# A change to a kernel

A Trainium2 kernel in raw Bass. Each change is traced through the code before it is run; then its result is given, and at the end why.

## The inputs

From the reference program:

~~~python
D_MODEL = 1024
BATCH = 1
SEQ = 512
DEPTH = 1
SSM_EXPAND = 2
D_INNER = SSM_EXPAND * D_MODEL
SSM_HEAD_DIM = 64
SSM_HEADS = D_INNER // SSM_HEAD_DIM
SSM_GROUPS = 8
SSM_HPG = SSM_HEADS // SSM_GROUPS
SSM_STATE = 128
SSM_CONV = 4
SSM_CHUNK = 128
SSM_XBC = D_INNER + 2 * SSM_GROUPS * SSM_STATE
ATT_HEAD_DIM = 64
ATT_HEADS = D_MODEL // ATT_HEAD_DIM
ATT_KV_GROUPS = 4
ATT_HPG = ATT_HEADS // ATT_KV_GROUPS
D_ATT = ATT_HEADS * ATT_HEAD_DIM
CMP_LEN = 32
CMP_STRIDE = 16
CMP_HIDDEN = 256
SEL_BLOCK = 64
SEL_TOPK = 16
WINDOW = 512
Q_BLOCK = 128
ROPE_THETA = 500000.0
ROPE_DIM = ATT_HEAD_DIM // 4
MLP_HIDDEN = 4 * D_MODEL
NORM_EPS = 1e-6
NEG = -1e30
BIG = 1e30
SPLIT_SIZES = (D_INNER, SSM_XBC, SSM_HEADS, D_ATT, 6 * ATT_KV_GROUPS * ATT_HEAD_DIM, 3 * ATT_HEADS, 2 * D_MODEL)
SPLIT_POINTS = tuple(int(v) for v in np.cumsum(SPLIT_SIZES)[:-1])
IN_COLS = sum(SPLIT_SIZES)
kernel_name = 'hybrid_ssd_nsa_gated_block'
~~~

The reference program's inputs, by name, type and shape:

~~~text
x: float32 [1, 512, 1024]
positions: int32 [1, 512]
g_norm_mix: float32 [1, 1024]
w_in: float32 [1, 1024, 10832]
conv_w: float32 [1, 4, 4096]
conv_b: float32 [1, 4096]
dt_bias: float32 [1, 32]
a_log: float32 [1, 32]
d_skip: float32 [1, 32]
g_ssm_norm: float32 [1, 2048]
w_ssm_branch: float32 [1, 2048, 1024]
cmp_pe_k: float32 [1, 32, 64]
cmp_pe_v: float32 [1, 32, 64]
w_cmp_k1: float32 [1, 2048, 256]
w_cmp_k2: float32 [1, 256, 64]
w_cmp_v1: float32 [1, 2048, 256]
w_cmp_v2: float32 [1, 256, 64]
w_attn_branch: float32 [1, 1024, 1024]
w_o: float32 [1, 1024, 1024]
g_norm_mlp: float32 [1, 1024]
w_up: float32 [1, 1024, 4096]
w_down: float32 [1, 4096, 1024]
g_norm_final: float32 [1024]
~~~

## The kernel

This version passes the check below. Parts that the changes do not touch are left out, as marked.

~~~python
from contextlib import ExitStack
import numpy as np
import concourse.bass as bass
from concourse import mybir
F32 = mybir.dt.float32
F32R = mybir.dt.float32r
BF16 = mybir.dt.bfloat16
I32 = mybir.dt.int32
ALU = mybir.AluOpType
ACT = mybir.ActivationFunctionType
AX = mybir.AxisListType
P = 128
S = 512
D = 1024
KT = D // P
NC = S // P
D_INNER = 2048
HEADS = 32
GROUPS = 8
HPG = HEADS // GROUPS
N_STATE = 128
XBC = D_INNER + 2 * GROUPS * N_STATE
CONV = 4
HD = 64
A_HEADS = 16
KVG = 4
R = A_HEADS // KVG
CMP = (S - 32) // 16 + 1
CMP_HID = 256
HIDDEN = 4 * D
EPS = 1e-6
NEG = -1e30
C_Z = 0
C_XS = D_INNER
C_B = C_XS + D_INNER
C_C = C_B + GROUPS * N_STATE
C_DT = C_XS + XBC
C_Q = C_DT + HEADS
C_KV = C_Q + A_HEADS * HD
C_AG = C_KV + 6 * KVG * HD
C_MIX = C_AG + 3 * A_HEADS
U_SMALL = 0
U_KV = 2
U_Q = U_KV + 12
U_SSM = U_Q + 8
U_MIX = U_SSM + 6 * GROUPS
U_WO = U_MIX + 40
U_MLP = U_WO + 8
UNITS = U_MLP + 64
K_ID, K_TRI, K_STRI, K_PERM, K_CB, K_CM, K_F = 0, 128, 256, 384, 512, 640, 768
K_HALF = 770
K_N = 770 + 128
MAGIC = 12582912.0
ROOT_SEED = 1597463007.0
TWO_PI = 2 * np.pi
PI_A = 6.28125
PI_B = float(np.float32(np.round((TWO_PI - PI_A) * 2**20) / 2**20))
PI_C = float(TWO_PI - PI_A - PI_B)
SIN_MAX = 3.1415925
def shape_constants():
# ... lines 61 to 80 left out
    c[1, K_HALF + HD:K_HALF + P] = 1.0
    return c
class Steps:
    def __init__(self, eng, sem):
        self.eng, self.sem, self.n, self.base = eng, sem, 0, 0
    def __call__(self, ins):
        ins.then_inc(self.sem, 1)
        self.n += 1
    def wait(self):
        self.eng.wait_ge(self.sem, self.base + self.n)
    def loop(self, it, per):
        self.before, self.per = self.n, per
        self.base, self.n = self.before + it * per, 0
    def end(self, rounds):
        assert self.n == self.per, (self.n, self.per)
        self.base, self.n = 0, self.before + rounds * self.per
def build(nc, a, out):
    ctx = ExitStack()
    with ctx:
        sem_names = {}
        def sem(name):
            return ctx.enter_context(nc.semaphore(name))
        at = [16512]
        def sb(name, shape, dt=F32, offset=None):
            size = 4 if dt in (F32, F32R, I32) else 2
            nbytes = (int(np.prod(shape[1:])) * size + 31) // 32 * 32
            where = at[0] if offset is None else offset
            if offset is None:
                at[0] += nbytes
            assert where + nbytes <= 229344, (name, where + nbytes)
            return nc.alloc_sbuf_tensor_at(name, list(shape), dt, offset=where)
        cst = sb("cst", [P, K_N])
        ident = cst[:, K_ID:K_ID + P]
# ... lines 114 to 245 left out
        V_CW, V_CB, V_GMIX, V_GSSM, V_GMLP, V_PE, V_D = 0, 128, 160, 168, 184, 192, 224
        bank = [ctx.enter_context(nc.psum_tensor(f"bank{i}", [P, 512], F32)) for i in range(8)]
# ... lines 248 to 306 left out
        cs_ready = sem("cs_ready")
        cs_read = sem("cs_read")
        cs_centred = sem("cs_centred")
        cs_exp = sem("cs_exp")
        cp_ready = sem("cp_ready")
        s_ready = sem("s_ready")
        max_ready = sem("max_ready")
        exp_ready = sem("exp_ready")
        prob_ready = sem("prob_ready")
        prob_turned = sem("prob_turned")
        over_sum_ready = sem("over_sum_ready")
        pT_act = sem("pT_act")
        pT_dve = sem("pT_dve")
        pv_done = sem("pv_done")
        o_done = sem("o_done")
        vcd_zeroed = sem("vcd_zeroed")
        ohi_ready = sem("ohi_ready")
# ... lines 324 to 358 left out
        yms_done = sem("yms_done")
        root_steps = sem("root_steps")
        yrs_spread = sem("yrs_spread")
        yrs_ready = sem("yrs_ready")
        yn_ready = sem("yn_ready")
        yhi_ready = sem("yhi_ready")
        ylo_ready = sem("ylo_ready")
        ssm_steps = sem("ssm_steps")
        mix_sig = sem("mix_sig")
        mix_sum = sem("mix_sum")
        mix_part = sem("mix_part")
        mhi_ready = sem("mhi_ready")
        mlo_ready = sem("mlo_ready")
        x1_loaded = sem("x1_loaded")
        gfin_loaded = sem("gfin_loaded")
        x1_ready = sem("x1_ready")
        n2_sumsq = [sem(f"n2_sumsq{i}") for i in range(2)]
        n2_pre = [sem(f"n2_pre{i}") for i in range(2)]
        n2_rms = [sem(f"n2_rms{i}") for i in range(2)]
        n2_rstd = [sem(f"n2_rstd{i}") for i in range(2)]
        sum_done = sem("sum_done")
        xn2_first = sem("xn2_first")
        xn2_ready = sem("xn2_ready")
        xn2_turned = sem("xn2_turned")
        h2hi_ready = sem("h2hi_ready")
        h2lo_ready = sem("h2lo_ready")
        relu_ready = sem("relu_ready")
        uf_ready = sem("uf_ready")
        uhi_ready = sem("uhi_ready")
        ulo_ready = sem("ulo_ready")
        down_added = sem("down_added")
        xg_ready = sem("xg_ready")
        out_first = sem("out_first")
        out_ready = sem("out_ready")
        out_stored = sem("out_stored")
        w_in = a["w_in"][0]
        def columns(weight, row0, col, width=P):
            return weight[row0:row0 + D, bass.ds(col, width)].rearrange("(k p) n -> p k n", p=P)
        def h_bank(k):
            return bank[(0, 1, 3, 4, 5, 6, 7, 2)[k]]
        def h2_bank(k):
            return bank[(2, 3, 0, 1, 4, 5, 6, 7)[k]]
        PAIRS = 2 * NC * KVG * 2
        def pair(n):
            return n // 32, NC - 1 - n // 8 % 4, n // 2 % 4, n % 2
        def width(n):
            return (pair(n)[1] + 1) * P
        def narrow(n):
            return width(n) <= 256
        score_place, scored, score_free = [], [], []
        ring, held, count = 2, [0] * 4, 0
        for n in range(PAIRS):
            banks = [ring % 4] if narrow(n) else [ring % 4, (ring + 1) % 4]
            ring += len(banks)
            score_place.append([(banks[0], r2 * width(n)) if narrow(n) else (banks[r2], 0) for r2 in range(2)])
            score_free.append([held[b] for b in banks])
            for k, b in enumerate(banks):
                held[b] = 2 * n + 2 if narrow(n) else 2 * n + 1 + k
            count += len(banks)
            scored.append([count, count] if narrow(n) else [count - 1, count])
        ahead, issued = [], 0
        for n in range(-1, PAIRS):
            now = []
            while issued < PAIRS and issued <= n + (3 if narrow(issued) else 2):
                now.append(issued)
                issued += 1
            ahead.append(now)
        def q_bank(u):
            return bank[u % 2 if u < 6 else u]
        def q_turned_bank(u):
            return bank[6 + u % 2]
        def cmp_bank(rr, pp):
            return bank[7] if rr and pp else bank[4 + pp]
        def cmp_rows(c):
            return c // NC, NC - 1 - c % NC
        def cmp_pair(c):
            return 8 * c - 2 if c else 1
        turn_no, cmp_no, copied = [], [], []
        act_copies = dve_copies = 0
        for n in range(PAIRS):
            if len(cmp_no) < 8 and n == cmp_pair(len(cmp_no)):
                cmp_no.append(len(copied))
                act_copies += 1
                copied.append((pT_act, act_copies))
            mine = []
            for by_act in ((n % 2 == 0,) if narrow(n) else (True, False)):
                mine.append(len(copied))
                if by_act:
                    act_copies += 1
                    copied.append((pT_act, act_copies))
                else:
                    dve_copies += 1
                    copied.append((pT_dve, dve_copies))
            turn_no.append(mine)
        def turned_bank(k):
            return bank[4 + k % 2]
        WO_ORDER = (0, 1, 2, 3)
        DOWN_ORDER = (2, 3, 0, 1)
        def wait_sum(eng, n, sums, done):
            if n < NC - 1:
                eng.wait_ge(sum_done, sums + (n + 1))
            else:
                eng.wait_ge(unit_done, done)
        block = ctx.enter_context(nc.Block())
        @block.sync
        def _(sp):
            sp.dma_start(cst[:], a["consts"]).then_inc(const_loaded, 16)
            for c in range(NC):
                sp.dma_start(x_sb[:, c, :], a["x"][0, c * P:(c + 1) * P, :]).then_inc(x_loaded[c], 16)
            sp.dma_start(rows1[:], a["conv_w"][0].rearrange("k (t p) -> (k t) p", p=P)).then_inc(rows_loaded, 16)
            at_row = 0
            for name in ("conv_b", "g_norm_mix", "g_ssm_norm", "g_norm_mlp"):
                n = a[name].shape[1] // P
                sp.dma_start(rows2[at_row:at_row + n, :],
                             a[name][0].rearrange("(t p) -> t p", p=P)).then_inc(rows_loaded, 16)
                at_row += n
            for name in ("cmp_pe_k", "cmp_pe_v"):
                sp.dma_start(rows2[at_row:at_row + 16, :],
                             a[name][0].rearrange("(j e) d -> j (e d)", e=2)).then_inc(rows_loaded, 16)
                at_row += 16
            with nc.allow_non_contiguous_dma(reason="a few small vectors"):
# ... lines 480 to 483 left out
            def load(u, slot, source):
                if not (isinstance(u, int) and u < 2):
                    sp.wait_ge(wlo_ready, u - 1)
                dst = raw[slot][:].rearrange("p (k n) -> p k n", k=source.shape[1])
                sp.dma_start(dst, source).then_inc(raw_loaded[slot], 16)
# ... lines 489 to 520 left out
            def rows(weight, row, half):
                return weight[bass.ds(row, 2 * P), half * 512:(half + 1) * 512].rearrange("(k p) n -> p k n", p=P)
            for j in range(8):
                load(U_WO + j, j % 2, rows(a["w_o"][0], (j % 4) * 2 * P, j // 4))
# ... lines 525 to 538 left out
        def loaded(u):
            return 16 * (u // 2 + 1)
        KV_LANDED = loaded(U_Q - 1)
        SSM_LANDED = KV_LANDED + 128 + 16
        MIX_LANDED = SSM_LANDED + 16 * 3 * GROUPS
        WO_LANDED = MIX_LANDED + 16 * 20
        MLP_LANDED = WO_LANDED + 16 * 4
        Z_READ = U_Q // 2 + 1
        @block.gpsimd
        def _(pool):
# ... lines 549 to 551 left out
            def low(slot):
                nc.gpsimd.tensor_tensor(wlo[slot][:], raw[slot][:], whi[slot][:].bitcast(F32),
                                        ALU.subtract).then_inc(wlo_ready, 1)
# ... lines 555 to 559 left out
            low(0)
            for n in range(PAIRS):
                rr, i, g, br = pair(n)
                pool.wait_ge(over_sum_ready, n + 1)
# ... lines 564 to 577 left out
        def _(act):
            def split(u, slot, landed):
                act.wait_ge(raw_loaded[slot], landed)
                if not (isinstance(u, int) and u < 2):
                    act.wait_ge(unit_done, u - 1)
                nc.scalar.activation(whi[slot][:], raw[slot][:], ACT.Copy).then_inc(whi_ready, 1)
# ... lines 584 to 654 left out
            def high_q(u):
                act.wait_ge(q_ready, u + 1)
                for e in range(2):
                    rows = slice(e * HD, (e + 1) * HD)
                    nc.scalar.activation(q_hl[rows, 2 * u + e, :], vtmp[rows, u % 2, :], ACT.Copy).then_inc(qhi_ready, 1)
            def q_split(u):
                act.wait_ge(unit_done, U_Q + u + 1)
                act.wait_ge(raw_loaded[u % 2], KV_LANDED + 32 * (u // 2 + 2) if u < 6 else KV_LANDED + 128 + 16)
                nc.scalar.activation(whi[u % 2][:], raw[u % 2][:], ACT.Copy).then_inc(whi_ready, 1)
            def q_plain(u):
                act.wait_ge(unit_done, U_Q + u + 1)
                if u >= 4:
                    act.wait_ge(cs_ready, u // 2 - 1)
                    act.wait_ge(q_swapped, u - 3)
                nc.scalar.activation(q_s[:, u % 4, 0:S], q_bank(u)[:], ACT.Copy,
                                     scale=float(HD) ** -0.5).then_inc(q_copied, 1)
            for u in range(6):
                q_split(u)
                q_plain(u)
                if u:
                    high_q(u - 1)
            def cmp_exp(c):
                act.wait_ge(cs_centred, c + 1)
                rr, i = cmp_rows(c)
                nc.scalar.activation(cs[:, rr, :, i], cs[:, rr, :, i], ACT.Exp).then_inc(cs_exp, 1)
            def exp(n, r2):
                at_step = 2 * n + r2
                act.wait_ge(max_ready, scored[n][r2])
                if at_step == 5:
                    act.wait_ge(q_cos_ready, 8)
                if at_step >= 6:
                    act.wait_ge(prob_turned, turn_no[n - 3][r2 if not narrow(n - 3) else 0] + 1)
                b, off = score_place[n][r2]
                nc.scalar.activation(prob[at_step % 6][:, 0:width(n)], bank[b][:, off:off + width(n)], ACT.Exp,
                                     bias=nmax[:, at_step % 8:at_step % 8 + 1],
                                     accum_out=esum[:, at_step % 8:at_step % 8 + 1]).then_inc(exp_ready, 1)
            def high_out(a):
                rr, i, g, _ = pair(2 * a)
                act.wait_ge(o_done, a + 1)
                nc.scalar.activation(o_hi[:, rr + 2 * g, i * P:(i + 1) * P],
                                     bank[6 + a % 2][:, 0:P], ACT.Copy).then_inc(ohi_ready, 1)
            def copy_cmp(c):
                act.wait_ge(prob_turned, cmp_no[c] + 1)
                if c >= NC:
                    act.wait_ge(o_done, 4 * (c - NC) + 4)
                nc.scalar.activation(pcT[cmp_rows(c)[1]][:].rearrange("p t k -> p (t k)"),
                                     turned_bank(cmp_no[c])[:, 0:256], ACT.Copy).then_inc(pT_act, 1)
            def copy_turned(n):
                rr = pair(n)[0]
                if narrow(n):
                    if n % 2:
                        return
                    to = pT[rr][:, 2 * (n % 2):2 * (n % 2) + 2, 0:width(n)]
                else:
                    to = pT[rr][:, 2 * (n % 2), 0:width(n)]
                act.wait_ge(prob_turned, turn_no[n][0] + 1)
                if n >= 2:
                    act.wait_ge(pv_done, n - 1)
                src = turned_bank(turn_no[n][0])
                if narrow(n):
                    src = src[:, 0:2 * width(n)].rearrange("p (r k) -> p r k", r=2)
                else:
                    src = src[:, 0:width(n)]
                nc.scalar.activation(to, src, ACT.Copy).then_inc(pT_act, 1)
            for m in ahead[0]:
                for r2 in range(2):
                    exp(m, r2)
                if m == 0:
                    high_q(5)
            q_split(6)
            q_plain(6)
            cmp_exp(0)
            high_q(6)
            q_plain(7)
            q_split(7)
            for n in range(PAIRS):
                for m in ahead[n + 1]:
                    if not narrow(m):
                        exp(m, 0)
                        exp(m, 1)
                for c in range(8):
                    if cmp_pair(c) == n:
                        copy_cmp(c)
                copy_turned(n)
                for m in ahead[n + 1]:
                    if narrow(m):
                        exp(m, 0)
                        exp(m, 1)
                if n % 8 == 2 and n < 58:
                    cmp_exp(n // 8 + 1)
                if n % 2 == 1 and n >= 3:
                    high_out((n - 3) // 2)
                if n == 2:
                    high_q(7)
            high_out(PAIRS // 2 - 1)
            def split_next(landed, done, slot):
                act.wait_ge(unit_done, done)
                act.wait_ge(raw_loaded[slot], landed)
                nc.scalar.activation(whi[slot][:], raw[slot][:], ACT.Copy).then_inc(whi_ready, 1)
            def high_y(g):
                for j in range(2):
                    act.wait_ge(yn_ready, g * 2 + (j + 1))
                    nc.scalar.activation(y_hi[:, bass.ds(g * 2 + j, 1), :], yt[:, j:j + 1, :], ACT.Copy).then_inc(yhi_ready, 1)
            def squares(g):
                for j in range(2):
                    act.wait_ge(y_gated, g * 2 + (j + 1))
                    nc.scalar.activation(sq[:, j, :], yt[:, j, :], ACT.Square).then_inc(ysq_ready, 1)
            def group(g, first):
                def arrive(j):
                    split_next(g * 48 + (SSM_LANDED + 16 * (j // 2 + 1)), g * 6 + (U_SSM + j + 1), j % 2)
                def tile_of(j):
                    return g * 2 + j if j < 2 else g + (16 if j == 2 else 24)
                def conv_first(j):
                    nc.scalar.activation(grp[:, j, :], bank[j % 2][:], ACT.Identity,
                                         scale=vt[:, bass.ds(tile_of(j) + (V_CW + 3 * 32), 1)],
                                         bias=vt[:, bass.ds(tile_of(j) + V_CB, 1)]).then_inc(conv_begun, 1)
                def half_tanh(j):
                    act.wait_ge(conv_summed, g * 4 + (j + 1))
                    if j >= 2:
                        act.wait_ge(conv_ready, g * 4 + (j - 1))
                    elif not first:
                        act.wait_ge(*((mdec_ready, g * 4) if j else (st_done, g)))
                    nc.scalar.activation(half_tanhs[j % 2], grp[:, j, :], ACT.Tanh).then_inc(conv_tanh, 1)
                def gate_tanh(j):
                    nc.scalar.activation(grp[:, 4 + j, :], bank[j][:], ACT.Tanh, scale=0.5).then_inc(z_tanh, 1)
                def seg_exp(c):
                    act.wait_ge(seg_summed, g * 4 + (c + 1))
                    fall = mdec[:, c].rearrange("p h l -> p (h l)")
                    nc.scalar.activation(fall, bank[6 + c % 2][:], ACT.Relu, scale=-1.0).then_inc(dec_read, 1)
                    act.wait_ge(dec_read, g * 4 + (c + 1))
                    nc.scalar.activation(fall, fall, ACT.Exp, scale=-1.0).then_inc(dec_exp, 1)
                arrive(0)
                if not first:
                    act.wait_ge(ssm_steps, g * 8 - 4)
# ... lines 789 to 829 left out
            def square2(i, half, n, c):
                m = NC * half + n
                if m >= 2:
                    act.wait_ge(n2_sumsq[i], m - 1)
                nc.scalar.activation(junk2[:, m % 2, :], x1[:, c, half * 512:half * 512 + 512],
                                     ACT.Square, accum_out=stat2[:, i, 8 * half + c:8 * half + c + 1]).then_inc(n2_sumsq[i], 1)
            def root_table(i):
                nc.scalar.activation(stat2[:, i, 20:21], eps_col[:, 0:1], ACT.Sqrt)
            def second_half(i, order, ready, count, src, sem_to):
                def scale(n):
                    c = order[n]
                    act.wait_ge(n2_rstd[i], n + 1)
                    nc.scalar.activation(xn2[:, c, 0:512], src[:, c, 0:512], ACT.Copy,
                                         scale=stat2[:, i, 12 + c:13 + c]).then_inc(sem_to, 1)
# ... lines 844 to 853 left out
            def split_wo(j):
                split_next(WO_LANDED + 16 * (j // 2 + 1), U_WO + j + 1, j % 2)
# ... lines 856 to 870 left out
                def split_mlp(j):
                    split_next(q * 128 + (MLP_LANDED + 16 * (j // 2 + 1)), q * 16 + (U_MLP + j + 1), j % 2)
# ... lines 873 to 892 left out
        def _(dve):
            step = Steps(dve, dve_steps)
            V = nc.vector
# ... lines 896 to 960 left out
            def blocks(i):
                if i == 0:
                    V.memset(hid[:], 0.0).then_inc(hid_zeroed, 1)
                    V.memset(kc[:], 0.0).then_inc(hid_zeroed, 1)
                else:
                    dve.wait_ge(hid_summed, 1)
                for jj in range(16):
                    V.tensor_scalar(blk[:, jj, 0:KVG * CMP].rearrange("p (g k) -> p g k", g=KVG),
                                    kcx[:, i, :, 2 * jj:2 * jj + 16 * (CMP - 1) + 1:16],
                                    vt[:, V_PE + 16 * i + jj:V_PE + 16 * i + jj + 1], None,
                                    ALU.add).then_inc(blk_ready, 1)
            for j in range(12):
                u = U_KV + j
                kind, pp = divmod(j, 2)
                if kind < 2:
                    dve.wait_ge(unit_done, u + 1)
                    for e in range(2):
# ... lines 978 to 982 left out
                        else:
                            ins.then_inc(unit_read[u % 2], 1)
                elif kind in (2, 4):
                    b = kind // 4
                    dve.wait_ge(unit_done, u + 1)
# ... lines 988 to 1040 left out
            V.memset(vcd[:], 0.0).then_inc(vcd_zeroed, 1)
            dve.wait_ge(vcd_zeroed, 1)
            for m in range(4):
                rows, two = slice(32 * m, 32 * m + 32), m // 2 * 2
                V.tensor_copy(vcd[rows, two:two + 2, m % 2 * HD:(m % 2 + 1) * HD],
                              bank[3][rows, two * HD:(two + 2) * HD].rearrange("p (g d) -> p g d", g=2)).then_inc(kvc_ready, 1)
            step.wait()
            for n, b in enumerate((1, 0)):
                for e in range(2):
                    rows = slice(e * HD, (e + 1) * HD)
                    dve.wait_ge(kkhi_ready, 4 * n + 2 * e + 2)
                    for to in (e, 1 - e):
                        V.tensor_tensor(kk[b][1][to * HD:(to + 1) * HD, e:KVG:2, :], kT[rows, b, :, :],
                                        kk[b][0][rows, e:KVG:2, :].bitcast(F32), ALU.subtract).then_inc(kklo_ready, 1)
            def cos_q(u):
                dve.wait_ge(q_copied, u + 1)
                if u >= 2:
                    dve.wait_ge(qlo_ready, 2 * u - 2)
                V.scalar_tensor_tensor(vtmp[:, u % 2, :], q_bank(u)[:], float(HD) ** -0.5, ropeC[:],
                                       ALU.mult, ALU.mult).then_inc(q_cos_ready, 1)
            def rope_q(u):
                dve.wait_ge(q_swapped, u + 1)
                if u:
                    dve.wait_ge(q_ready, u)
                roped = vtmp[:, u % 2, :]
                step(V.tensor_tensor(rtmp[:], q_turned_bank(u)[:], ropeS[:], ALU.mult))
                dve.wait_ge(q_cos_ready, u + 1)
                step.wait()
                V.tensor_tensor(roped, roped, rtmp[:], ALU.add).then_inc(q_ready, 1)
            def low_q(u):
                for e in range(2):
                    rows = slice(e * HD, (e + 1) * HD)
                    dve.wait_ge(qhi_ready, 2 * u + e + 1)
                    V.tensor_tensor(q_hl[(1 - e) * HD:(2 - e) * HD, 2 * u + e, :], vtmp[rows, u % 2, :],
                                    q_hl[rows, 2 * u + e, :].bitcast(F32), ALU.subtract).then_inc(qlo_ready, 1)
            def cmp_read(rr, pp):
                dve.wait_ge(cs_ready, rr * 2 + (pp + 1))
                for e in range(2):
                    V.tensor_tensor(cs[:, rr, e, :, 2 * pp:2 * pp + 2],
                                    cmp_bank(rr, pp)[:].rearrange("p (i h e k) -> p i h e k", i=NC, e=2, k=32)[:, :, :, e],
                                    cbias[:].unsqueeze(2).to_broadcast([P, NC, 2, 32]),
                                    ALU.add).then_inc(cs_read, 1)
            def cmp_centre(c):
                rr, i = cmp_rows(c)
                if c:
                    dve.wait_ge(prob_turned, cmp_no[c - 1] + 1)
                else:
                    dve.wait_ge(cs_read, 4)
                if c == NC:
                    dve.wait_ge(cs_read, 8)
                step(V.tensor_reduce(cst8[:, 3, :].rearrange("p (e h) -> p e h", e=2), cs[:, rr, :, i], AX.X, ALU.max))
                step.wait()
                V.tensor_tensor(cs[:, rr, :, i], cs[:, rr, :, i],
                                cst8[:, 3, :].rearrange("p (e h) -> p e h", e=2).unsqueeze(3).to_broadcast([P, 2, 4, 32]),
                                ALU.subtract).then_inc(cs_centred, 1)
            def cmp_probs(c):
                rr, i = cmp_rows(c)
                dve.wait_ge(cs_exp, c + 1)
                now = cs[:, rr, :, i]
                step(V.tensor_reduce(cst8[:, 0, :].rearrange("p (e h) -> p e h", e=2), now, AX.X, ALU.add))
                step.wait()
                step(V.tensor_tensor(now, now, cmask[:, i, :].unsqueeze(1).unsqueeze(1).to_broadcast([P, 2, 4, 32]),
                                     ALU.mult))
                step(V.reciprocal(cst8[:, 1, :], cst8[:, 0, :]))
                step.wait()
                gates = gate[:, i, 0:16].rearrange("p (m e r) -> p e m r", m=2, e=2)[:, :, :, 2 * rr:2 * rr + 2]
                step(V.tensor_tensor(cst8[:, 2, :].rearrange("p (e m r) -> p e m r", e=2, m=2),
                                     cst8[:, 1, :].rearrange("p (e m r) -> p e m r", e=2, m=2), gates, ALU.mult))
                step.wait()
                V.tensor_tensor(now, now, cst8[:, 2, :].rearrange("p (e h) -> p e h", e=2).unsqueeze(3).to_broadcast([P, 2, 4, 32]),
                                ALU.mult).then_inc(cp_ready, 1)
            def row_max(n):
                w, at_step = width(n), 2 * n % 8
                b, off = score_place[n][0]
                dve.wait_ge(s_ready, scored[n][0])
                if narrow(n):
                    V.tensor_reduce(nmax[:, at_step:at_step + 2], bank[b][:, 0:2 * w].rearrange("p (r k) -> p r k", r=2),
                                    AX.X, ALU.max, negate=True).then_inc(max_ready, 1)
                else:
                    V.tensor_reduce(nmax[:, at_step:at_step + 1], bank[b][:, 0:w], AX.X, ALU.max,
                                    negate=True).then_inc(max_ready, 1)
                    dve.wait_ge(s_ready, scored[n][1])
                    V.tensor_reduce(nmax[:, at_step + 1:at_step + 2], bank[score_place[n][1][0]][:, 0:w], AX.X, ALU.max,
                                    negate=True).then_inc(max_ready, 1)
            def over_sum(n):
                dve.wait_ge(exp_ready, 2 * n + 2)
                if n >= 4:
                    dve.wait_ge(prob_ready, 2 * n - 6)
                at_step = 2 * n % 8
                V.reciprocal(rsum[:, at_step:at_step + 2], esum[:, at_step:at_step + 2]).then_inc(over_sum_ready, 1)
            def copy_turned(n):
                rr, w = pair(n)[0], width(n)
                if narrow(n) and n % 2 == 0:
                    return
                dve.wait_ge(prob_turned, turn_no[n][-1] + 1)
                if n >= 2:
                    dve.wait_ge(pv_done, n - 1)
                src = turned_bank(turn_no[n][-1])
                if narrow(n):
                    V.tensor_copy(pT[rr][:, 2 * (n % 2):2 * (n % 2) + 2, 0:w],
                                  src[:, 0:2 * w].rearrange("p (r k) -> p r k", r=2)).then_inc(pT_dve, 1)
                else:
                    V.tensor_copy(pT[rr][:, 2 * (n % 2) + 1, 0:w], src[:, 0:w]).then_inc(pT_dve, 1)
            def low_out(a):
                rr, i, g, _ = pair(2 * a)
                dve.wait_ge(ohi_ready, a + 1)
                where = (slice(None), rr + 2 * g, slice(i * P, (i + 1) * P))
                V.tensor_tensor(o_lo[where], bank[6 + a % 2][:, 0:P], o_hi[where].bitcast(F32),
                                ALU.subtract).then_inc(olo_ready, 1)
            for u in range(6):
                if u >= 2:
                    low_q(u - 2)
                cos_q(u)
                if u:
                    rope_q(u - 1)
                if u in (2, 4):
                    cmp_read(0, u // 2 - 1)
            for m in ahead[0]:
                row_max(m)
            low_q(4)
            rope_q(5)
            over_sum(0)
            cmp_read(1, 0)
            low_q(5)
            cos_q(6)
            cmp_centre(0)
            rope_q(6)
            low_q(6)
            cos_q(7)
            for n in range(PAIRS):
                for m in ahead[n + 1]:
                    row_max(m)
                if n + 1 < PAIRS:
                    over_sum(n + 1)
                if n == 0:
                    cmp_probs(0)
                copy_turned(n)
                if n % 2 == 1 and n >= 3:
                    low_out((n - 3) // 2)
                if n == 1:
                    rope_q(7)
                if n == 2:
                    cmp_read(1, 1)
                if n == 3:
                    low_q(7)
                if n % 8 == 1 and n < 57:
                    cmp_centre(n // 8 + 1)
                if n % 8 == 3 and n < 59:
                    cmp_probs(n // 8 + 1)
            low_out(PAIRS // 2 - 1)
            def norm_root(g, sums=5):
                mean, part, corr = (bank[sums][:, i * NC:(i + 1) * NC] for i in range(3))
                dve.wait_ge(yms_done, g + 1)
                root_step = Steps(dve, root_steps)
                root_step.base = g * 10
                root_step(V.tensor_scalar(mean, mean, EPS, None, ALU.add))
                root_step.wait()
                root_step(V.tensor_scalar(root[:].bitcast(I32), mean.bitcast(I32), -0.5, ROOT_SEED, ALU.mult, ALU.add))
                for again in range(3):
                    root_step.wait()
                    root_step(V.tensor_tensor(part, mean, root[:], ALU.mult))
                    root_step.wait()
                    root_step(V.scalar_tensor_tensor(corr, part, -0.5, root[:], ALU.mult, ALU.mult))
                    root_step.wait()
                    ins = V.scalar_tensor_tensor(root[:], corr, 1.5, root[:], ALU.add, ALU.mult)
                    if again < 2:
                        root_step(ins)
                    else:
                        ins.then_inc(yrs_ready, 1)
                assert root_step.n == 10
            def normed_y(g, spread=5):
                dve.wait_ge(y_gated, g * 2 + 2)
                dve.wait_ge(yrs_spread, g + 1)
                for j in range(2):
                    V.scalar_tensor_tensor(yt[:, j, :], yt[:, j, :], vt[:, bass.ds(g * 2 + (V_GSSM + j), 1)], bank[spread][:],
                                           ALU.mult, ALU.mult).then_inc(yn_ready, 1)
            def sum_squares(g):
                dve.wait_ge(ysq_ready, g * 2 + 2)
                V.tensor_tensor(sq[:, 0, :], sq[:, 0, :], sq[:, 1, :], ALU.add).then_inc(sq_summed, 1)
            def low_y(g):
                for j in range(2):
                    where = bass.ds(g * 2 + j, 1)
                    dve.wait_ge(yhi_ready, g * 2 + (j + 1))
                    dve.wait_ge(yn_ready, g * 2 + (j + 1))
                    V.tensor_tensor(y_lo[:, where, :], yt[:, j:j + 1, :], y_hi[:, where, :].bitcast(F32),
                                    ALU.subtract).then_inc(ylo_ready, 1)
            steps = Steps(dve, ssm_steps)
            dve.wait_ge(decay_split, 4)
            def gated(g):
                for j in range(2):
                    dve.wait_ge(eo_ready, g * 2 + (j + 1))
                    dve.wait_ge(yo_done, g * 2 + (j + 1))
                    steps(V.tensor_tensor(eo[:, j, :], bank[4 + j][:, P:S], eo[:, j, :], ALU.mult))
                    steps.wait()
                    steps(V.tensor_tensor(yt[:, j, P:S], yt[:, j, P:S], eo[:, j, :], ALU.add))
                    dve.wait_ge(unit_read[j], g + Z_READ)
                    steps.wait()
                    V.scalar_tensor_tensor(yt[:, j, :], yt[:, j, :], 0.5, grp[:, 4 + j, :],
                                           ALU.mult, ALU.mult).then_inc(y_gated, 1)
# ... lines 1240 to 1242 left out
                def seg_heads_now():
                    if not first:
                        dve.wait_ge(seg_summed, g * 4)
                    for to in picked:
                        V.tensor_scalar(to[HD:P], pick[HD:P, heads].unsqueeze(2).to_broadcast([HD, HPG, P]), -1.0, None,
                                        ALU.mult).then_inc(seg_heads, 1)
                def seg_operand(c):
                    if c >= 2:
                        dve.wait_ge(seg_summed, g * 4 + (c - 1))
                    V.tensor_tensor(picked[c % 2][0:HD],
                                    decay_rows[HD:P, c * P:(c + 1) * P].bitcast(F32).unsqueeze(1).to_broadcast([HD, HPG, P]),
                                    pick[HD:P, heads].unsqueeze(2).to_broadcast([HD, HPG, P]),
                                    ALU.mult).then_inc(segr_ready, 1)
# ... lines 1256 to 1268 left out
                def silu(j):
                    dve.wait_ge(conv_tanh, g * 4 + (j + 1))
                    V.scalar_tensor_tensor(grp[:, j, :], half_tanhs[j % 2], 1.0, grp[:, j, :],
                                           ALU.add, ALU.mult).then_inc(conv_ready, 1)
                def gate_silu(j):
                    dve.wait_ge(z_tanh, g * 2 + (j + 1))
                    V.scalar_tensor_tensor(grp[:, 4 + j, :], grp[:, 4 + j, :], 1.0, bank[j][:],
                                           ALU.add, ALU.mult).then_inc(unit_read[j], 1)
# ... lines 1277 to 1362 left out
            def before_roots(i):
                dve.wait_ge(n2_sumsq[i], NC)
                V.tensor_scalar(stat2[:, i, 4:8], stat2[:, i, 0:4], 1.0 / D, EPS, ALU.mult, ALU.add).then_inc(n2_pre[i], 1)
            def one_over(i, n, c):
                dve.wait_ge(n2_rms[i], n + 1)
                V.reciprocal(stat2[:, i, 12 + c:13 + c], stat2[:, i, 16 + c:17 + c]).then_inc(n2_rstd[i], 1)
                dve.wait_ge(n2_rstd[i], n + 1)
                return stat2[:, i, 12 + c:13 + c]
            def normed(n):
                c = WO_ORDER[n]
                V.tensor_scalar(xn2[:, c, 512:D], x1[:, c, 512:D], one_over(0, n, c), None, ALU.mult).then_inc(xn2_ready, 1)
# ... lines 1374 to 1387 left out
            def final(n):
                c = DOWN_ORDER[n]
                V.scalar_tensor_tensor(xn2[:, c, 512:D], x1[:, c, 512:D], one_over(1, n, c), gfin[:, 512:D],
                                       ALU.mult, ALU.mult).then_inc(out_ready, 1)
# ... lines 1392 to 1422 left out
        def _(pe):
            T = nc.tensor
# ... lines 1425 to 1459 left out
            def swap(src, bank_to, signal):
                T.matmul(bank_to[:], perm, src, start=True, stop=True).then_inc(signal, 1)
            def turn_v(b, pp):
                pe.wait_ge(unit_read[(U_KV + 4 * b + 6 + pp) % 2], (U_KV + 4 * b + 6 + pp) // 2 + 1)
                if b:
                    pe.wait_ge(v_ready, pp + 1)
                elif pp == 0:
                    pe.wait_ge(gate_ready, 1)
                for c in range(NC):
                    mm = T.transpose(bank[4 + pp][:, c * P:(c + 1) * P], vtmp[:, pp, c * P:(c + 1) * P], ident)
                mm.then_inc(v_turned, 1)
            def swap_k(b, pp):
                pe.wait_ge(unit_read[(U_KV + 4 * b + 4 + pp) % 2], (U_KV + 4 * b + 4 + pp) // 2 + 1)
                if b:
                    pe.wait_ge(k_ready, pp + 1)
                swap(kT[:, b, pp, :], bank[6 + pp], k_swapped)
# ... lines 1476 to 1539 left out
            def q_unit(u, first=0, last=3 * KT):
                if first == 0:
                    pe.wait_ge(whi_ready, U_Q + u + 1)
                    if u < 2:
                        pe.wait_ge(unit_read[u], U_Q // 2)
                    elif u < 6:
                        pe.wait_ge(q_copied, u - 1)
                        pe.wait_ge(q_cos_ready, u - 1)
# ... lines 1548 to 1559 left out
            def swap_q(u):
                if u >= 6:
                    pe.wait_ge(q_cos_ready, u + 1)
                elif u >= 2:
                    pe.wait_ge(q_ready, u - 1)
                pe.wait_ge(q_copied, u + 1)
                swap(q_s[:, u % 4, 0:S], q_turned_bank(u), q_swapped)
            def cmp_scores(rr, pp):
                pe.wait_ge(q_copied, rr * 4 + (2 * pp + 2))
                to = cmp_bank(rr, pp)
                if rr and pp:
                    pe.wait_ge(q_ready, 8)
                elif rr:
                    pe.wait_ge(cs_read, 2)
                for i in range(NC):
                    for r2 in range(2):
# ... lines 1576 to 1580 left out
            def scores(n):
# ... lines 1582 to 1584 left out
                for r2 in range(2):
                    u = rr * 4 + 2 * pp + r2
                    b, off = score_place[n][r2]
                    if i == NC - 1 and br == 0:
                        pe.wait_ge(qlo_ready, 2 * u + 2)
                    if r2 == 0 or not narrow(n):
                        if score_free[n][r2]:
                            pe.wait_ge(exp_ready, score_free[n][r2])
                    for part in kk[br]:
                        T.matmul(bank[b][:, off:off + w], q_hl[:, 2 * u + e, i * P:(i + 1) * P], part[:, g, 0:w],
                                 start=(part is kk[br][0] and off == 0), stop=(part is kk[br][1]),
                                 skip_group_check=narrow(n))
                    if not narrow(n):
                        T.matmul(bank[b][:, i * P:(i + 1) * P], ident_bf[:], causal_bf[:],
                                 start=False, stop=True, skip_group_check=True).then_inc(s_ready, 1)
                if narrow(n):
                    T.matmul(bank[b][:, 0:2 * w].rearrange("p (r k) -> p r k", r=2)[:, :, i * P:(i + 1) * P], ident_bf[:],
                             causal_bf[:].unsqueeze(1).to_broadcast([P, 2, P]),
                             start=False, stop=True, skip_group_check=True).then_inc(s_ready, 1)
            def turn_to(k):
                if k >= 2:
                    pe.wait_ge(*copied[k - 2])
                else:
                    pe.wait_ge(cs_read, 6)
                return turned_bank(k)
            def turn_cmp(c):
                pe.wait_ge(cp_ready, c + 1)
                to = turn_to(cmp_no[c])
                for t in range(2):
                    mm = T.transpose(to[:, t * P:(t + 1) * P],
                                     cs[:, cmp_rows(c)[0], t, cmp_rows(c)[1]].rearrange("p h k -> p (h k)"), ident)
                mm.then_inc(prob_turned, 1)
            def turn(n):
                i = pair(n)[1]
                for r2 in range(2):
                    pe.wait_ge(prob_ready, 2 * n + r2 + 1)
                    if r2 == 0 or not narrow(n):
                        to = turn_to(turn_no[n][r2])
                    off = r2 * width(n) if narrow(n) else 0
                    for t in range(i + 1):
                        mm = T.transpose(to[:, off + t * P:off + (t + 1) * P],
                                         prob[(2 * n + r2) % 6][:, t * P:(t + 1) * P], ident)
                    if r2 or not narrow(n):
                        mm.then_inc(prob_turned, 1)
            def weigh(n):
                rr, i, g, br = pair(n)
                a = n // 2
                if br == 0 and a >= 2:
                    pe.wait_ge(olo_ready, a - 1)
                if a == 0:
                    pe.wait_ge(q_ready, 7)
                elif a == 1:
                    pe.wait_ge(cs_read, 8)
                for k in turn_no[n]:
                    pe.wait_ge(*copied[k])
                for t in range(i + 1):
                    for r2 in range(2):
                        mm = T.matmul(bank[6 + a % 2][r2 * HD:(r2 + 1) * HD, 0:P], vtok[:, br, t, g * HD:(g + 1) * HD],
                                      pT[rr][:, 2 * (n % 2) + r2, t * P:(t + 1) * P],
                                      start=(br == 0 and t == 0), stop=(br == 1 and t == i), skip_group_check=True)
                mm.then_inc(pv_done, 1)
                if br:
                    c = 4 * rr + NC - 1 - i
                    pe.wait_ge(*copied[cmp_no[c]])
                    pe.wait_ge(kvc_ready, 6)
                    T.matmul(bank[6 + a % 2][:, 0:P], vcd[:, g, :], pcT[i][:, g % 2, :],
                             start=False, stop=True, skip_group_check=True).then_inc(o_done, 1)
            q_unit(0)
            pe.wait_ge(kvc_ready, 6)
            for u in range(1, 6):
                q_unit(u)
                swap_q(u - 1)
                if u in (2, 4):
                    cmp_scores(0, u // 2 - 1)
            pe.wait_ge(kklo_ready, 8)
            scores(0)
            pe.wait_ge(q_cos_ready, 6)
            scores(1)
            swap_q(5)
            cmp_scores(1, 0)
            q_unit(6)
            q_unit(7, 0, 2 * KT)
            swap_q(6)
            q_unit(7, 2 * KT, 3 * KT)
            for n in range(PAIRS):
                for m in ahead[n + 1]:
                    scores(m)
                for c in range(8):
                    if cmp_pair(c) == n:
                        turn_cmp(c)
                turn(n)
                if n:
                    weigh(n - 1)
                if n == 1:
                    swap_q(7)
                if n == 2:
                    cmp_scores(1, 1)
            weigh(PAIRS - 1)
            pe.wait_ge(exp_ready, 2 * PAIRS)
            def from_state(g):
                pe.wait_ge(prev_ready, g * 3 + 3)
                for j in range(2):
                    for c in range(1, NC):
                        mm = T.matmul(bank[4 + j][:, c * P:(c + 1) * P], prev[:, c - 1, j * P:(j + 1) * P],
                                      grp[:, 3, c * P:(c + 1) * P], start=True, stop=True)
                    mm.then_inc(yo_done, 1)
            def norm_sum(g, sums=5):
                pe.wait_ge(sq_summed, g + 1)
                pe.wait_ge(y_gated, g * 2 + 2)
                for c in range(NC):
                    mm = T.matmul(bank[sums][:, c:c + 1], sq[:, 0, c * P:(c + 1) * P], mean_ssm[:, 0:1], start=True, stop=True)
                mm.then_inc(yms_done, 1)
            def norm_spread(g, spread=5):
                pe.wait_ge(yrs_ready, g + 1)
                for c in range(NC):
                    mm = T.matmul(bank[spread][:, c * P:(c + 1) * P], root[:, c:c + 1].to_broadcast([P, P]), ident,
                                  start=True, stop=True)
                mm.then_inc(yrs_spread, 1)
            def group(g, first):
                def group_unit(j):
                    if j < 2:
                        pe.wait_ge(unit_read[j], g + Z_READ - 1)
                    else:
                        pe.wait_ge(conv_summed, g * 4 + (j - 1))
                    unit(g * 6 + (U_SSM + j), j % 2)
                def seg(c):
                    pe.wait_ge(segr_ready, g * 4 + (c + 1))
                    pe.wait_ge(seg_heads, g * 2 + 2)
                    if c >= 2:
                        pe.wait_ge(dec_read, g * 4 + (c - 1))
                    elif first:
                        pe.wait_ge(olo_ready, PAIRS // 2)
                    else:
                        pe.wait_ge(eo_ready, g * 2 - 1 + c)
                    T.matmul(bank[6 + c % 2][:], decay_rows[:, c * P:(c + 1) * P], picked[c % 2][:].rearrange("p h l -> p (h l)"),
                             start=True, stop=True).then_inc(seg_summed, 1)
# ... lines 1721 to 1724 left out
                for j in range(1, 4):
                    group_unit(j)
                    seg(j)
                    if j == 2 and not first:
                        norm_sum(g - 1)
                    elif j == 3 and not first:
                        norm_spread(g - 1)
                group_unit(4)
# ... lines 1733 to 1788 left out
            def product_rows(u, slot, banks, hi, lo, kb, order):
                def high(c):
                    for k in range(2):
                        for n, part in enumerate((hi, lo)):
                            T.matmul(banks[c][:], part[:, 2 * kb + k, c * P:(c + 1) * P],
                                     whi[slot][:, k * 512:(k + 1) * 512],
                                     start=(kb == 0 and k == 0 and n == 0), stop=False)
                def low(c):
                    for k in range(2):
                        mm = T.matmul(banks[c][:], hi[:, 2 * kb + k, c * P:(c + 1) * P],
                                      wlo[slot][:, k * 512:(k + 1) * 512], start=False, stop=(kb == 3 and k == 1))
                    return mm
                pe.wait_ge(whi_ready, u + 1)
                if kb < 3:
# ... lines 1803 to 1815 left out
            def spread_last():
                norm_spread(GROUPS - 1, spread=6)
# ... lines 1818 to 1838 left out
            for j in range(8):
                half, kb = divmod(j, 4)
                if kb == 3 and half == 0:
                    pe.wait_ge(mlo_ready, KT + 2)
                elif kb == 0 and half == 0:
                    pe.wait_ge(mlo_ready, KT + 1)
                product_rows(U_WO + j, j % 2, bank[4 * half:4 * half + 4], m_hi, m_lo, kb, WO_ORDER)
            def turn_h2(k, c):
                return T.transpose(h2_bank(k)[:, c * P:(c + 1) * P], xn2[:, c, k * P:(k + 1) * P], ident)
            for n, c in enumerate(WO_ORDER):
                pe.wait_ge(xn2_first, n + 1)
# ... lines 1850 to 1874 left out
def kernel(**inputs):
# ... lines 1876 to 1882 left out
    for name, value in inputs.items():
        v = _np.ascontiguousarray(value)
        arrays[f"in_{name}"] = v
        args[name] = nc.dram_tensor(f"in_{name}", v.shape, _mybir.dt.from_np(v.dtype), kind="ExternalInput").ap()
    out = nc.dram_tensor("out", (1, S, D), F32, kind="ExternalOutput").ap()
    build(nc, args, out)
    r = _run(nc, [arrays], core_ids=[0])
    return r.results[0]["out"]
~~~

## The check

Each version is built for the chip and then run in the instruction-level simulator with its race detector on. The run must end, and the outputs must be finite and agree with the reference within bounds. A version can fail by a data race, a semaphore race, a deadlock, NaN or inf, wrong values, a read of memory that it has not written, or a refusal by the build. The simulator fills memory that was never written with NaN and refuses most reads of bytes that still belong to an earlier tile.

## Change 1, to the kernel above

~~~diff
--- before.py
+++ after.py
@@ -400,7 +400,8 @@
             return bank[(2, 3, 0, 1, 4, 5, 6, 7)[k]]
         PAIRS = 2 * NC * KVG * 2
         def pair(n):
-            return n // 32, NC - 1 - n // 8 % 4, n // 2 % 4, n % 2
+            long, g, short = n // 16 % 2, n // 4 % 4, n // 2 % 2
+            return n // 32, (long if short else NC - 1 - long), g, n % 2
         def width(n):
             return (pair(n)[1] + 1) * P
         def narrow(n):
@@ -430,9 +431,11 @@
         def cmp_bank(rr, pp):
             return bank[7] if rr and pp else bank[4 + pp]
         def cmp_rows(c):
-            return c // NC, NC - 1 - c % NC
+            return c // NC, (3, 0, 2, 1)[c % NC]
+        def cmp_of(rr, i):
+            return NC * rr + (1, 3, 2, 0)[i]
         def cmp_pair(c):
-            return 8 * c - 2 if c else 1
+            return (1, 3, 14, 16, 30, 32, 46, 48)[c]
         turn_no, cmp_no, copied = [], [], []
         act_copies = dve_copies = 0
         for n in range(PAIRS):
@@ -696,7 +699,7 @@
             def copy_cmp(c):
                 act.wait_ge(prob_turned, cmp_no[c] + 1)
                 if c >= NC:
-                    act.wait_ge(o_done, 4 * (c - NC) + 4)
+                    act.wait_ge(o_done, (7, 8, 15, 16)[c - NC])
                 nc.scalar.activation(pcT[cmp_rows(c)[1]][:].rearrange("p t k -> p (t k)"),
                                      turned_bank(cmp_no[c])[:, 0:256], ACT.Copy).then_inc(pT_act, 1)
             def copy_turned(n):
@@ -724,6 +727,7 @@
             q_split(6)
             q_plain(6)
             cmp_exp(0)
+            cmp_exp(1)
             high_q(6)
             q_plain(7)
             q_split(7)
@@ -740,8 +744,9 @@
                     if narrow(m):
                         exp(m, 0)
                         exp(m, 1)
-                if n % 8 == 2 and n < 58:
-                    cmp_exp(n // 8 + 1)
+                for c in range(2, 8):
+                    if n == cmp_pair(c) - 4:
+                        cmp_exp(c)
                 if n % 2 == 1 and n >= 3:
                     high_out((n - 3) // 2)
                 if n == 2:
@@ -1082,12 +1087,7 @@
                                     ALU.add).then_inc(cs_read, 1)
             def cmp_centre(c):
                 rr, i = cmp_rows(c)
-                if c:
-                    dve.wait_ge(prob_turned, cmp_no[c - 1] + 1)
-                else:
-                    dve.wait_ge(cs_read, 4)
-                if c == NC:
-                    dve.wait_ge(cs_read, 8)
+                dve.wait_ge(cs_read, 4 if c < NC else 8)
                 step(V.tensor_reduce(cst8[:, 3, :].rearrange("p (e h) -> p e h", e=2), cs[:, rr, :, i], AX.X, ALU.max))
                 step.wait()
                 V.tensor_tensor(cs[:, rr, :, i], cs[:, rr, :, i],
@@ -1164,6 +1164,7 @@
             low_q(5)
             cos_q(6)
             cmp_centre(0)
+            cmp_centre(1)
             rope_q(6)
             low_q(6)
             cos_q(7)
@@ -1172,8 +1173,8 @@
                     row_max(m)
                 if n + 1 < PAIRS:
                     over_sum(n + 1)
-                if n == 0:
-                    cmp_probs(0)
+                if n < 2:
+                    cmp_probs(n)
                 copy_turned(n)
                 if n % 2 == 1 and n >= 3:
                     low_out((n - 3) // 2)
@@ -1183,10 +1184,11 @@
                     cmp_read(1, 1)
                 if n == 3:
                     low_q(7)
-                if n % 8 == 1 and n < 57:
-                    cmp_centre(n // 8 + 1)
-                if n % 8 == 3 and n < 59:
-                    cmp_probs(n // 8 + 1)
+                for c in range(2, 8):
+                    if n == cmp_pair(c) - 5:
+                        cmp_centre(c)
+                    elif n == cmp_pair(c) - 3:
+                        cmp_probs(c)
             low_out(PAIRS // 2 - 1)
             def norm_root(g, sums=5):
                 mean, part, corr = (bank[sums][:, i * NC:(i + 1) * NC] for i in range(3))
@@ -1644,7 +1646,7 @@
                                       start=(br == 0 and t == 0), stop=(br == 1 and t == i), skip_group_check=True)
                 mm.then_inc(pv_done, 1)
                 if br:
-                    c = 4 * rr + NC - 1 - i
+                    c = cmp_of(rr, i)
                     pe.wait_ge(*copied[cmp_no[c]])
                     pe.wait_ge(kvc_ready, 6)
                     T.matmul(bank[6 + a % 2][:, 0:P], vcd[:, g, :], pcT[i][:, g % 2, :],
~~~

### Trace

1. The hunks, in order:
 - `pair`: the row block `i` now alternates, `long if short else NC - 1 - long`. It feeds `width`, `narrow`, `score_place`, `scored`, `score_free`, `ahead` and `turn_no`.
 - `cmp_rows` is permuted, `cmp_of` is new, and `cmp_pair` becomes a table.
 - ACT `copy_cmp`: the `o_done` thresholds become `(7, 8, 15, 16)`.
 - ACT prologue gains `cmp_exp(1)`. In the loop `cmp_exp` moves to `cmp_pair(c) - 4`.
 - DVE `cmp_centre`: the waits on `prob_turned` and on `cs_read` 4/8 become one `cs_read` wait. `cmp_centre(1)` joins the prologue.
 - DVE loop: `cmp_probs(n)` for n < 2, then `cmp_centre` at -5 and `cmp_probs` at -3.
 - PE `weigh`: `c = cmp_of(rr, i)`.
 The bodies of `scores`, `cmp_scores` and `q_unit` are partly left out.

2. `pair` by hand.
 - n=0,1: long 0, short 0, so i=3, width 512, wide.
 - n=2,3: short 1, so i=0, width 128, narrow.
 - n=4,5: g=1, i=3. n=14,15: g=3, i=0.
 - n=16,17: i=2, width 384, wide. n=18,19: i=1, width 256, narrow.
 - n=63: rr=1, long 1, g=3, short 1, i=1.
 Every (rr, i, g, br) occurs once, so `o_hi[:, rr + 2 * g, ...]` is still fully covered.

3. `cmp_rows` and `cmp_of`. `(3, 0, 2, 1)` sends c%4 = 0,1,2,3 to i = 3,0,2,1. `(1, 3, 2, 0)[i]` sends i=3 to 0, i=0 to 1, i=2 to 2 and i=1 to 3. The two are inverse.

4. Is each compressed turn issued before the `weigh` that needs it? `weigh(n - 1)` runs in trip n.
 - i=3 first needs c=0 in `weigh(1)`, trip 2; `turn_cmp(0)` is in trip 1.
 - i=0 needs c=1 in trip 4; it is turned in trip 3.
 - i=2 needs c=2 in trip 18; turned in trip 14. i=1 needs c=3 in trip 20; turned in trip 16.
 - For rr=1 the needs are trips 34, 36, 50 and 52, against 30, 32, 46 and 48.
 `pe.wait_ge(*copied[cmp_no[c]])` guards each use, so placement holds.

5. Reuse of `pcT[i]` for c >= 4. In rr=0 the last a for i=3 is 6 (n=12,13), so `o_done` must be 7. For i=0 it is a=7, so 8. For i=2 it is a=14, so 15, and for i=1 it is a=15, so 16. The table order 3,0,2,1 gives `(7, 8, 15, 16)`, which matches.

6. The removed `prob_turned` wait in `cmp_centre`. It kept the writer of `cst8` and `cs` behind an earlier turn. `cs[:, rr, :, i]` is a separate slice per c, so the turn of c-1 reads other bytes. `cst8[:, 3]` is written and read on DVE alone; the second `cmp_centre` overwrites it after the previous call's subtract, with only the `cs_read` wait between. The prologue pair `cmp_centre(0)`, `cmp_centre(1)` leaves that reuse to DVE order; the Trainium skill says the next DVE operation normally starts once the pipe is empty, and reserves its staleness warning for read-after-write. Whether the detector accepts this write-after-read is left open here.

7. Now the lookahead, built from `narrow`: `while issued < PAIRS and issued <= n + (3 if narrow(issued) else 2)`. First trip, n = -1:
 - issued=0: wide, 0 <= 1, taken.
 - issued=1: wide, 1 <= 1, taken.
 - issued=2: narrow now, 2 <= 2, taken.
 - issued=3: narrow, 3 <= 2 fails.
 So `ahead[0] = [0, 1, 2]`. Before the change pair 2 was wide (i=3), 2 <= 1 failed, and the list was [0, 1].
 Next, n=0: issued=3 is narrow, 3 <= 3, taken; 4 is wide, 4 <= 2 fails. `ahead[1] = [3]`.

8. Who walks `ahead[0]`? ACT has `for m in ahead[0]:` with `exp(m, r2)`, and DVE has `for m in ahead[0]: row_max(m)`. PE does not: its prologue has the literal calls `scores(0)` and `scores(1)`, and its loop takes `ahead[n + 1]` from n=0, so it starts at [3]. Is `scores(2)` issued anywhere else? No printed PE line issues it; the left-out lines sit inside function bodies or outside this stretch. `scores(2)` is therefore never issued.

9. The counts. Pair 0 takes banks 2 and 3, `scored[0] = [1, 2]`. Pair 1 takes banks 0 and 1, `scored[1] = [3, 4]`. Pair 2 takes bank 2 alone, `scored[2] = [5, 5]`. Each wide pair raises `s_ready` by 2, so after `scores(1)` it stands at 4. DVE `row_max(2)` executes `dve.wait_ge(s_ready, scored[n][0])`, a wait for 5.

10. Could PE reach `scores(3)` and supply the fifth increment by accident? Before its loop PE runs `swap_q(6)`, which has `pe.wait_ge(q_cos_ready, u + 1)`, that is 7. The seventh `q_cos_ready` comes from `cos_q(6)` on DVE, which stands after the `ahead[0]` loop, after `low_q(4)`, `rope_q(5)`, `cmp_read(1, 0)`. DVE is still at `row_max(2)`. PE waits on DVE and DVE waits on PE: a closed cycle. PE may stop even earlier in a left-out line of `q_unit(6)`, which changes nothing.

11. ACT closes a second cycle. `exp(2, 0)` waits for `max_ready` 5, which `row_max(2)` never gives. Even past it, `exp(2, 1)` is at_step 5 and has `act.wait_ge(q_cos_ready, 8)`; that needs `cos_q(7)`, which waits `q_copied` 8 from `q_plain(7)`, placed later on ACT than this `exp`.

12. Does another fault come earlier? Up to `scores(1)` the three queues run code whose addresses and waits are as before: pairs 0 and 1 are still i=3, g=0. The new `cmp_centre(1)` of step 6 sits after the blocked `row_max(2)` on DVE, and `cmp_exp(1)` after the blocked `exp(2, 0)` on ACT, so neither executes. No operand shape changes to an illegal one; narrow forms already existed.

13. Weighing. The compressed-branch tables are consistent. The fault is the interplay of `pair` with `ahead`: pair 2 moves into the prologue list that DVE and ACT walk, while PE's prologue stays literal. It is certain on every schedule and met before the loop over pairs starts. The forecast is a deadlock with DVE waiting for `s_ready` 5, PE for `q_cos_ready` or something behind it, and ACT for `max_ready` 5.

Verdict before the run: it deadlocks (chance of passing: 3 in 100).

### Result

The version deadlocked.

~~~text
DeadlockException: Deadlock detected!
simulate(): machine quiescent with 60 timeline(s) still parked — deadlock:
  core 0 I-2628: parked on SemWait { wait: SyncWait { sync_type: semaphore, id: 169, ant_name: Some("s_ready"), wait_mode: sem_ge_imm, wait_value: Some(5), wait_reg: None }, receive_overhead_ns: 7 }
  core 0 I-4993: parked on SemWait { wait: SyncWait { sync_type: semaphore, id: 159, ant_name: Some("q_ready"), wait_mode: sem_ge_imm, wait_value: Some(6), wait_reg: None }, receive_overhead_ns: 29 }
[cut]
~~~

## Trying a fix

Steps 7 to 10 found it: the parked `s_ready` 5 is `row_max(2)`. `q_ready` 6 comes from `rope_q(5)`, queued behind it; its waiter is likely a left-out line. The list is cut. Pair 2 must leave `ahead[0]`; step 6's reuse of `cst8` also needs own waits.

~~~diff
--- before.py
+++ after.py
@@ -421,5 +421,5 @@
         for n in range(-1, PAIRS):
             now = []
-            while issued < PAIRS and issued <= n + (3 if narrow(issued) else 2):
+            while issued < PAIRS and issued <= n + (3 if n >= 0 and narrow(issued) else 2):
                 now.append(issued)
                 issued += 1
@@ -1089,4 +1089,6 @@
                 rr, i = cmp_rows(c)
                 dve.wait_ge(cs_read, 4 if c < NC else 8)
+                if c:
+                    dve.wait_ge(cs_centred, c)
                 step(V.tensor_reduce(cst8[:, 3, :].rearrange("p (e h) -> p e h", e=2), cs[:, rr, :, i], AX.X, ALU.max))
                 step.wait()
@@ -1097,4 +1099,6 @@
                 rr, i = cmp_rows(c)
                 dve.wait_ge(cs_exp, c + 1)
+                if c:
+                    dve.wait_ge(cp_ready, c)
                 now = cs[:, rr, :, i]
                 step(V.tensor_reduce(cst8[:, 0, :].rearrange("p (e h) -> p e h", e=2), now, AX.X, ALU.add))
~~~

`ahead[0]` becomes [0, 1], matching the literal `scores` calls, and `ahead[1]` becomes [2, 3], which all three engines walk. `scores(2)` and `scores(3)` need only `exp_ready` 1 and 2. The added waits count earlier DVE increments, so they cannot block. They order the reuse of `cst8[:, 3]` and `cst8[:, 2]`. The remaining risk is storage shared in left-out lines, such as the now earlier `pcT[0]`, or a Pool line tied to the old order. Chance of passing: 77 in 100.

The patched version passed the check.

The run confirms that holding pair 2 out of `ahead[0]` cures the deadlock; the patched version was not run on a chip. No run tested the two `cst8` waits alone, so "also needs own waits" is unproven; they may add more order than needed. Given up is pair 2's lookahead before the loop. "likely a left-out line" was a guess: the printed `high_q(5)` on ACT makes that wait, though the message names no engine, and a left-out line may make it too. "need only" also rests on left-out lines of `scores`.

## Why change 1 failed

The deciding rule comes from the code: a wait needs an issued increment, so a pair that DVE and ACT take from `ahead[0]` must be among those that PE's prologue names. Before the change pair 2 was wide, and 2 <= 1 failed. A chip would hang on these same waits (not run).

The trace in hindsight. The trace's forecast was right, and steps 7 to 9 decided it. Step 13 is false in "ACT for `max_ready` 5": ACT reaches `high_q(5)` right after `exp(0, 1)` and waits there for `q_ready` 6. Step 12 is false for the same reason in "after the blocked `exp(2, 0)`": ACT stops at `high_q(5)`, before `exp(1, 0)`. The second cycle of step 11 is real in the code but is never reached.

Where PE stops stays unsettled, as step 10 allows. Step 6's doubt about the reuse of `cst8` stays open too: the first run ends before `cmp_centre(1)`, and the patched version has waits there.

To carry over. When a change alters pair widths that feed a computed lookahead list, rebuild the list's first entries by hand and compare them on every engine, above all where one engine's prologue names its calls literally while the others walk the list.
